# A change to a kernel

A Trainium2 kernel in Tile. Each change is traced through the code before it is run; then its result is given, and at the end why.

## The inputs

From the reference program:

~~~python
D_MODEL = 1024
BATCH = 1
SEQ = 1024
DEPTH = 1
PLE_DIM = 256
D_FF = 2816
FFN_RES_WEIGHT = 0.5
NORM_EPS = 1e-6
Q_BLOCK = 128
MLA_HEADS = 8
MLA_NOPE = 64
MLA_ROPE = 32
MLA_QK = MLA_NOPE + MLA_ROPE
MLA_V = 64
Q_LORA = 384
KV_LORA = 256
ROPE_BASE = 10000.0
SB_HEADS = 8
SB_HEAD_DIM = 64
SB_WIDTH = SB_HEADS * SB_HEAD_DIM
MLA_WIDTH = MLA_HEADS * MLA_V
COL_CQ = Q_LORA
COL_CKV = KV_LORA
COL_KROPE = MLA_ROPE
COL_SB = 3 * SB_WIDTH
COL_GATES = 2 * D_MODEL
IN_COLS = COL_CQ + COL_CKV + COL_KROPE + COL_SB + COL_GATES
SPLITS = list(np.cumsum([COL_CQ, COL_CKV, COL_KROPE, COL_SB])[:])
kernel_name = "hybrid_mla_stickbreaking_macaron_ple"
_drawn_inputs = setup_inputs
def setup_inputs(seed: int = 0) -> dict:
    key = jax.random.key(seed)
    ks = iter(jax.random.split(key, 32))
    f32 = jnp.float32
    def w(shape, fan_in):
        return jax.random.normal(next(ks), (DEPTH,) + shape, f32) * fan_in ** -0.5
    def gain(n):
        return 1.0 + 0.02 * jax.random.normal(next(ks), (DEPTH, n), f32)
    x = jax.random.normal(next(ks), (BATCH, SEQ, D_MODEL), f32)
    p = jax.random.normal(next(ks), (DEPTH, BATCH, SEQ, PLE_DIM), f32)
    offset = jax.random.randint(next(ks), (BATCH, 1), 0, 1024, dtype=jnp.int32)
    positions = offset + jnp.arange(SEQ, dtype=jnp.int32)[None, :]
    return {
        "x": x,
        "p": p,
        "positions": positions,
        "ffn1_norm": gain(D_MODEL),
        "ffn1_w_in": w((D_MODEL, 2 * D_FF), D_MODEL),
        "ffn1_w_out": w((D_FF, D_MODEL), D_FF),
        "mix_norm": gain(D_MODEL),
        "w_in": w((D_MODEL, IN_COLS), D_MODEL),
        "q_latent_norm": gain(Q_LORA),
        "w_q_up": w((Q_LORA, MLA_HEADS * MLA_QK), Q_LORA),
        "kv_latent_norm": gain(KV_LORA),
        "w_kv_up": w((KV_LORA, MLA_HEADS * (MLA_NOPE + MLA_V)), KV_LORA),
        "q_head_norm": gain(MLA_QK),
        "k_head_norm": gain(MLA_QK),
        "w_branch_mla": w((MLA_WIDTH, D_MODEL), MLA_WIDTH),
        "w_branch_sb": w((SB_WIDTH, D_MODEL), SB_WIDTH),
        "w_out": w((D_MODEL, D_MODEL), D_MODEL),
        "ffn2_norm": gain(D_MODEL),
        "ffn2_w_in": w((D_MODEL, 2 * D_FF), D_MODEL),
        "ffn2_w_out": w((D_FF, D_MODEL), D_FF),
        "ple_norm": gain(D_MODEL),
        "w_ple_gate": w((D_MODEL, D_MODEL), D_MODEL),
        "w_ple_proj": w((PLE_DIM, D_MODEL), PLE_DIM),
    }
def setup_inputs(seed=0):
    import zlib
    import numpy as np
    out = dict(_drawn_inputs(seed))
    spreads = {}
    factors = {'ffn1_norm': 7.431,
     'mix_norm': 7.003,
     'q_latent_norm': 8.0,
     'kv_latent_norm': 8.0,
     'q_head_norm': 8.0,
     'k_head_norm': 8.0,
     'ffn2_norm': 21.882,
     'ple_norm': 200.0,
     'w_ple_gate': 30.992,
     'p': 8.0,
     'w_ple_proj': 8.0}
    for name, (base, spread) in spreads.items():
        noise = np.random.default_rng([zlib.crc32(name.encode()), seed]).standard_normal(out[name].shape)
        drawn = base * np.exp(spread * noise) if base else spread * noise
        out[name] = __import__('jax').numpy.asarray(drawn.astype(out[name].dtype))
    for name, factor in factors.items():
        out[name] = (out[name] * factor).astype(out[name].dtype)
    return out
~~~

## The kernel

This version passes the check below. Parts that the changes do not touch are left out, as marked.

~~~python
import math
from contextlib import ExitStack
import numpy as np
import concourse.bass as bass
import concourse.tile as tile
from concourse import mybir
from concourse.masks import make_identity
from concourse._compat import with_exitstack
F32 = mybir.dt.float32
F32R = mybir.dt.float32r
BF16 = mybir.dt.bfloat16
I32 = mybir.dt.int32
AF = mybir.ActivationFunctionType
ALU = mybir.AluOpType
AX = mybir.AxisListType
P = 128
S = 1024
DM = 1024
NT = S // P
KT = DM // P
DFF = 2816
NF = DFF // P
PLE = 256
H = 8
NOPE = 64
ROPE = 32
QK = 96
DV = 64
QL = 384
KVL = 256
SBW = 512
C_SBQ = QL + KVL + ROPE
C_SBK = C_SBQ + SBW
C_SBV = C_SBK + SBW
C_G = C_SBV + SBW
EPS = 1e-6
NEG = -1e30
HI, LO = 0, 1
RES = 0.0
@with_exitstack
def hybrid_layer_kernel(
    ctx: ExitStack, tc: tile.TileContext,
    x, p, positions, ffn1_norm, ffn1_w_in, ffn1_w_out, mix_norm, w_in,
    q_latent_norm, w_q_up, kv_latent_norm, w_kv_up, q_head_norm, k_head_norm,
    w_branch_mla, w_branch_sb, w_out, ffn2_norm, ffn2_w_in, ffn2_w_out,
    ple_norm, w_ple_gate, w_ple_proj, out,
):
    nc = tc.nc
    x, out = x[0], out[0]
    p = p[0, 0]
    (ffn1_w_in, ffn1_w_out, w_in, w_q_up, w_kv_up, w_branch_mla, w_branch_sb, w_out,
     ffn2_w_in, ffn2_w_out, w_ple_gate, w_ple_proj) = (
        w[0] for w in (ffn1_w_in, ffn1_w_out, w_in, w_q_up, w_kv_up, w_branch_mla,
                       w_branch_sb, w_out, ffn2_w_in, ffn2_w_out, w_ple_gate, w_ple_proj))
    const = ctx.enter_context(tc.tile_pool(name="const", bufs=1))
    upool = ctx.enter_context(tc.tile_pool(name="u", bufs=4))
    rawp = ctx.enter_context(tc.tile_pool(name="raw", bufs=3))
    dpool = ctx.enter_context(tc.tile_pool(name="d", bufs=6))
    small = ctx.enter_context(tc.tile_pool(name="small", bufs=4))
    dram = ctx.enter_context(tc.tile_pool(name="dram", bufs=1, space=bass.MemoryType.DRAM))
    psA = ctx.enter_context(tc.tile_pool(name="psA", bufs=2, space=bass.MemoryType.PSUM))
    psT = ctx.enter_context(tc.tile_pool(name="psT", bufs=4, space=bass.MemoryType.PSUM))
    def phase(stack, name, bufs=1):
        return stack.enter_context(tc.tile_pool(name=name, bufs=bufs, reuse_waits="tile"))
    def acc_tile():
        return psA.tile([P, 1024], F32, tag="A", name="A")
    def bank():
        return psT.tile([P, 512], F32, tag="T", name="T")
    ident = const.tile([P, P], F32, name="ident")
    make_identity(nc, ident)
    identb = const.tile([P, P], BF16, name="identb")
    nc.vector.tensor_copy(identb, ident)
    maskf = const.tile([P, P], F32, name="maskf")
    mask_mla = const.tile([P, P], BF16, name="mask_mla")
    mask_sb = const.tile([P, P], BF16, name="mask_sb")
    for m, op in ((mask_mla, ALU.is_ge), (mask_sb, ALU.is_gt)):
        nc.gpsimd.memset(maskf, 0.0)
        nc.gpsimd.affine_select(out=maskf, in_=maskf, compare_op=op, fill=NEG, base=0,
                                pattern=[[-1, P]], channel_multiplier=1)
        nc.vector.tensor_copy(m, maskf)
    warm = bank()
    for _ in range(24):
        nc.tensor.transpose(warm[:, :P], ident, ident)
    mhalf = const.tile([P, 8], F32, name="mhalf")
    nc.vector.memset(mhalf, -0.5)
    h_spill = dram.tile([S, DM], F32, name="h_spill")
    sbq_d = dram.tile([H, 2, 64, S], F32, name="sbq_d")
    sbk_d = dram.tile([H, 2, 64, S], F32, name="sbk_d")
    sbv_d = dram.tile([H, S, P], F32, name="sbv_d")
    q_d = dram.tile([H, QK, 2, S], F32, name="q_d")
    k_d = dram.tile([H, QK, 2, S], F32, name="k_d")
    v_d = dram.tile([H, S, P], F32, name="v_d")
    gate_d = dram.tile([2 * KT, P, S], F32, name="gate_d")
    msb_d = dram.tile([KT, P, S], F32, name="msb_d")
    pp_d = dram.tile([S, DM], F32, name="pp_d")
    def new_d(dtype=F32R):
        return dpool.tile([P, 2, 1024], dtype, tag="D", name="D")
    def load_split(parts, n):
        raw = rawp.tile([P, 1024], F32, tag="raw", name="raw")
        for c0, src in parts:
            a, b = src.shape[1], src.shape[2]
            nc.sync.dma_start(out=raw[:, c0:c0 + a * b].rearrange("p (a b) -> p a b", a=a), in_=src)
        d = new_d()
        nc.scalar.copy(d[:, HI, :n], raw[:, :n])
        nc.gpsimd.tensor_sub(d[:, LO, :n], raw[:, :n], d[:, HI, :n].bitcast(F32))
        return d
    def w_cols(w, c0):
        d = load_split([(0, w[:, c0:c0 + P].rearrange("(k q) c -> q k c", q=P))], 1024)
        return d.rearrange("q l (k c) -> q l k c", k=KT)
    def w_rows(w, r0, c0, n, k=1):
        d = load_split([(0, w[r0:r0 + k * P, c0:c0 + n].rearrange("(k q) c -> q k c", q=P))], k * n)
        return d[:, :, :k * n].rearrange("q l (k c) -> q l k c", k=k)
    pe = {"t": 0.0, "busy": False}
    later = []
    def tick(ns):
        pe["t"] += ns
        if pe["busy"]:
            return
        pe["busy"] = True
        while later and later[0][0] <= pe["t"]:
            later.pop(0)[2]()
        pe["busy"] = False
    def defer(ns, key, fn):
        later.append((pe["t"] + ns, key, fn))
        later.sort(key=lambda e: e[0])
    def need(key):
        mine = [e for e in later if e[1] == key]
        for e in mine:
            later.remove(e)
        for e in mine:
            e[2]()
    def mm(ps, lhs, rhs, start, stop):
        nc.tensor.matmul(ps, lhs, rhs, start=start, stop=stop)
        tick(max(107.0, 0.4219 * ps.shape[-1]))
    def transpose(ps, src):
        nc.tensor.transpose(ps, src, ident)
        tick(107.0)
    def mm3(ps, lh, ll, rh, rl, start, stop):
        mm(ps, lh, rh, start, False)
        mm(ps, lh, rl, False, False)
        mm(ps, ll, rh, False, stop)
    def rsqrt_mean(ss, n, cols=1, add=None):
        r = small.tile([P, 8], F32, tag="r", name="r")
        if add is not None:
            nc.gpsimd.tensor_scalar(r[:, :cols], ss, add, 1.0 / n, op0=ALU.add, op1=ALU.mult)
            nc.gpsimd.tensor_scalar(r[:, :cols], r[:, :cols], EPS, None, op0=ALU.add)
        else:
            nc.gpsimd.tensor_scalar(r[:, :cols], ss, 1.0 / n, EPS, op0=ALU.mult, op1=ALU.add)
        nc.gpsimd.tensor_tensor(r[:, :cols], r[:, :cols], mhalf[:, :cols], op=ALU.pow)
        return r
    def bcast_row(pool, v, n):
        g = pool.tile([P, n], F32, tag="gbc", name="gbc", bufs=1)
        nc.sync.dma_start(out=g[:, :n], in_=v.partition_broadcast(P))
        return g
    def split_psum(hi, lo, ps):
        nc.scalar.copy(hi, ps)
        nc.vector.tensor_sub(lo, ps, hi.bitcast(F32))
    def new_u():
        return [[upool.tile([P, KT, 512], F32R, tag="u", name="u") for _ in range(2)] for _ in range(2)]
    def norm_tile(pool, u, h, t, g, wait=9500.0):
        un = pool.tile([P, 1024], F32, tag="un", name="un", bufs=3)
        ss = small.tile([P, 8], F32, tag="ss", name="ss")
        nc.scalar.activation(un, h[:, t, :], AF.Square, accum_out=ss[:, 0:1])
        r = rsqrt_mean(ss[:, 0:1], DM)
        nc.vector.scalar_tensor_tensor(un, h[:, t, :], r[:, 0:1], g, op0=ALU.mult, op1=ALU.mult)
        half, c = t // 4, (t % 4) * P
        def transposed():
            for b in range(2):
                ps = bank()
                for j in range(4):
                    transpose(ps[:, j * P:(j + 1) * P], un[:, (4 * b + j) * P:(4 * b + j + 1) * P])
                split_psum(u[half][HI][:, 4 * b:4 * b + 4, c:c + P], u[half][LO][:, 4 * b:4 * b + 4, c:c + P],
                           ps.rearrange("q (j c) -> q j c", j=4))
        defer(wait, (id(u), half), transposed)
    def proj_cols(ps, d, u, half, k0=0, kn=KT):
        need((id(u), half))
        for k in range(kn):
            mm3(ps, d[:, HI, k], d[:, LO, k], u[half][HI][:, k0 + k], u[half][LO][:, k0 + k],
                k == 0, k == kn - 1)
    def down_chunk(h, hid, dw, scale):
        n = len(hid)
        for t in range(NT):
            for c in range(2):
                ps = bank()
                for j in range(n):
                    tok = slice(t * P, (t + 1) * P)
                    col = slice(c * 512, (c + 1) * 512)
                    mm3(ps, hid[j][:, HI, tok], hid[j][:, LO, tok], dw[j][:, HI, 0, col], dw[j][:, LO, 0, col],
                        j == 0, j == n - 1)
                hs = h[:, t, c * 512:(c + 1) * 512]
                if scale == 1.0:
                    nc.vector.tensor_add(hs, ps, hs)
                else:
                    nc.vector.scalar_tensor_tensor(hs, ps, scale, hs, op0=ALU.mult, op1=ALU.add)
            yield t
    def split_hidden(hid, c, m):
        nc.scalar.copy(hid[:, HI, c], m)
        nc.gpsimd.tensor_sub(hid[:, LO, c], m, hid[:, HI, c].bitcast(F32))
    def chunked(pool, h, n, up, wo, scale, after):
        load, compute = up
        def rows(f0):
            return [w_rows(wo, (f0 + j) * P, 0, 1024) for j in range(2)]
        def down(hids, dw, last=False):
            for t in down_chunk(h, hids, dw, scale):
                if last:
                    after(t)
        d0, d1 = load(0), load(1)
        hids = [compute(0, d0), compute(1, d1)]
        for f in range(0, n - 4, 2):
            d0 = load(f + 2)
            dw = rows(f)
            d1 = load(f + 3)
            nxt = [compute(f + 2, d0)]
            down(hids, dw)
            nxt.append(compute(f + 3, d1))
            hids = nxt
        d0, d1 = load(n - 2), load(n - 1)
        dw = rows(n - 4)
        hids.append(compute(n - 2, d0))
        dw += rows(n - 2)
        hids.append(compute(n - 1, d1))
        down(hids, dw, last=True)
    def ffn(pool, h, u, wi, wo, after):
        def load(f):
            return w_cols(wi, f * P), w_cols(wi, DFF + f * P)
        def up(f, d):
            da, db = d
            hid = pool.tile([P, 2, S], F32R, tag="hid", name="hid", bufs=4)
            for half in range(2):
                ps = acc_tile()
                proj_cols(ps[:, :512], da, u, half)
                proj_cols(ps[:, 512:], db, u, half)
                sg = hp.tile([P, 2, 512], F32, tag="un", name="sg", bufs=3)
                nc.scalar.activation(sg[:, 0], ps[:, :512], AF.Silu)
                nc.vector.tensor_mul(sg[:, 1], ps[:, 512:], sg[:, 0])
                split_hidden(hid, slice(half * 512, (half + 1) * 512), sg[:, 1])
            return hid
        chunked(pool, h, NF, (load, up), wo, 0.5, after)
    st_h = ExitStack()
    hp = phase(st_h, "h")
    h = hp.tile([P, NT, DM], F32, name="h")
    st = ExitStack()
    fp = phase(st, "ffn1", 2)
    praw = fp.tile([P, NT, PLE], F32, tag="hid", name="praw", bufs=4)
    pt_ = [fp.tile([P, 2, S], F32R, tag="hid", name="pT", bufs=4) for _ in range(2)]
    def load_p(b):
        nc.sync.dma_start(out=praw[:, 4 * b:4 * b + 4], in_=p[b * 512:(b + 1) * 512, :].rearrange("(t q) c -> q t c", q=P))
    dp_ = [w_rows(w_ple_proj, 0, 0, 512, 2)]
    load_p(0)
    load_p(1)
    dp_.append(w_rows(w_ple_proj, 0, 512, 512, 2))
    u = new_u()
    for t in range(NT):
        nc.sync.dma_start(out=h[:, t, :], in_=x[t * P:(t + 1) * P, :])
        if t == 0:
            g1 = bcast_row(hp, ffn1_norm, DM)
    for b in range(2):
        for k in range(2):
            tp = bank()
            for j in range(4):
                transpose(tp[:, j * P:(j + 1) * P], praw[:, 4 * b + j, k * P:(k + 1) * P])
            split_psum(pt_[k][:, HI, b * 512:(b + 1) * 512], pt_[k][:, LO, b * 512:(b + 1) * 512], tp)
    for c in range(2):
        col = slice(c * 512, (c + 1) * 512)
        for t in range(NT):
            b, tok = t // 4, slice(t * P, (t + 1) * P)
            if t % 4 == 0:
                po = fp.tile([P, 4, 512], F32, tag="hid", name="po", bufs=4)
            ps = bank()
            for k in range(2):
                mm3(ps, pt_[k][:, HI, tok], pt_[k][:, LO, tok], dp_[c][:, HI, k], dp_[c][:, LO, k], k == 0, k == 1)
            nc.scalar.copy(po[:, t % 4], ps)
            if t % 4 == 3:
                nc.sync.dma_start(out=pp_d[b * 512:(b + 1) * 512, col].rearrange("(t q) c -> q t c", q=P), in_=po)
            n = c * NT + t
            if n >= 4 and n % 2 == 0:
                norm_tile(hp, u, h, n // 2 - 2, g1, 3500.0)
    for t in range(6, NT):
        norm_tile(hp, u, h, t, g1, 2500.0 * (t - 5))
    um = new_u()
    gm = bcast_row(hp, mix_norm, DM)
    def after1(t):
        norm_tile(hp, um, h, t, gm)
        nc.sync.dma_start(out=h_spill[t * P:(t + 1) * P, :], in_=h[:, t, :])
    ffn(fp, h, u, ffn1_w_in, ffn1_w_out, after1)
    st.close()
    u = um
    def branch_w(w, ct):
        d = load_split([(0, w[:, ct * P:(ct + 1) * P].rearrange("(k q) c -> q k c", q=P))], 512)
        return d[:, :, :512].rearrange("q l (k c) -> q l k c", k=4)
    def load_row(src, i):
        gt = rawp.tile([P, 1024], F32, tag="raw", name="gt")
        nc.sync.dma_start(out=gt, in_=src[i])
        return gt
    def branch_mm(ps, d, o, tk):
        for k in range(4):
            mm3(ps, d[:, HI, k], d[:, LO, k], o[HI][:, k, tk], o[LO][:, k, tk], k == 0, k == 3)
    def gates():
        nxt = w_cols(w_in, C_G)
        for gi in range(2 * KT):
            d = nxt
            if gi + 1 < 2 * KT:
                nxt = w_cols(w_in, C_G + (gi + 1) * P)
            go = rawp.tile([P, 1024], F32, tag="raw", name="gate")
            for half in range(2):
                ps = bank()
                for k in range(KT):
                    mm3(ps, d[:, HI, k], d[:, LO, k], u[half][HI][:, k], u[half][LO][:, k], k == 0, k == KT - 1)
                    yield
                nc.scalar.activation(go[:, half * 512:(half + 1) * 512], ps, AF.Sigmoid)
            nc.sync.dma_start(out=gate_d[gi], in_=go)
    def branches_sb(first):
        nxt = first
        for ct in range(KT):
            d = nxt
            if ct + 1 < KT:
                nxt = branch_w(w_branch_sb, ct + 1)
            gt = load_row(gate_d, KT + ct)
            bt = rawp.tile([P, 1024], F32, tag="raw", name="bt")
            for half in range(2):
                tk = slice(half * 512, (half + 1) * 512)
                ps = bank()
                for k in range(4):
                    mm3(ps, d[:, HI, k], d[:, LO, k], o_t[1][HI][:, k, tk], o_t[1][LO][:, k, tk], k == 0, k == 3)
                    yield
                nc.scalar.copy(bt[:, tk], ps)
                nc.gpsimd.tensor_mul(bt[:, tk], bt[:, tk], gt[:, tk])
            nc.sync.dma_start(out=msb_d[ct], in_=bt)
    filler = [gates()]
    left = [16 * 48 * 216.0]
    o_t = []
    pairs = []
    def fill(ns):
        t0 = pe["t"]
        while pe["t"] < t0 + ns:
            if next(filler[0], filler) is filler:
                break
        left[0] -= pe["t"] - t0
    st = ExitStack()
    m0 = phase(st, "mix0")
    for dst, base in ((sbq_d, C_SBQ), (sbk_d, C_SBK)):
        for c2 in range(2):
            ds = [w_cols(w_in, base + (2 * c2 + j) * P) for j in range(2)]
            for half in range(2):
                for j2 in range(2):
                    ct = 2 * c2 + j2
                    ps = bank()
                    proj_cols(ps, ds[j2], u, half)
                    ev = m0.tile([P, 2, 512], F32R, tag="ev", name="ev", bufs=2)
                    split_psum(ev[:, HI], ev[:, LO], ps)
                    for j in range(2):
                        nc.sync.dma_start(out=dst[2 * ct + j, :, :, half * 512:(half + 1) * 512]
                                          .rearrange("l q n -> q l n"), in_=ev[64 * j:64 * j + 64].bitcast(F32))
    st.close()
    st_h.close()
    st = ExitStack()
    mp = phase(st, "mix")
    cq_t = mp.tile([P, 2, 3, S], F32R, name="cq_t")
    ckv_t = mp.tile([P, 2, 2, S], F32R, name="ckv_t")
    pos_i = mp.tile([P, NT], I32, name="pos_i")
    nc.sync.dma_start(out=pos_i, in_=positions.rearrange("o (t q) -> q (o t)", q=P))
    pos_f = mp.tile([P, NT], F32, name="pos_f")
    nc.vector.tensor_copy(pos_f, pos_i)
    inv = mp.tile([P, 16], F32, name="inv")
    inv_freq = np.float32(10000.0) ** (-np.arange(0, ROPE, 2, dtype=np.float32) / np.float32(ROPE))
    for j in range(16):
        nc.vector.memset(inv[:, j:j + 1], float(inv_freq[j]))
    ang = mp.tile([P, NT, 16], F32, name="ang")
# ... lines 369 to 371 left out
    p1 = 3217.0 / 512.0
# ... lines 373 to 376 left out
    red = mp.tile([P, NT, 16], F32, name="red")
    nc.vector.tensor_copy(red, ang)
    for i, unit in enumerate((2.0 ** 20, 2.0 ** 10, 1.0)):
        kq = mp.tile([P, NT, 16], F32, name=f"kq{i}")
# ... lines 381 to 393 left out
    sin_t = mp.tile([P, NT, 16], F32, name="sin_t")
    cos_t = mp.tile([P, NT, 16], F32, name="cos_t")
    nc.scalar.activation(sin_t, red, AF.Sin)
    nc.scalar.activation(cos_t, red, AF.Sin, scale=0.5)
    nc.vector.tensor_mul(cos_t, cos_t, cos_t)
    nc.vector.tensor_scalar(cos_t, cos_t, -2.0, 1.0, op0=ALU.mult, op1=ALU.add)
    gq = mp.tile([P, ROPE], F32, name="gq")
    gk = mp.tile([P, ROPE], F32, name="gk")
# ... lines 402 to 404 left out
    for g in (gq, gk):
        ct_ = mp.tile([P, NT, 2, 16], F32, name=f"ctab{len(tabs)}")
        st_ = mp.tile([P, NT, 2, 16], F32, name=f"stab{len(tabs)}")
# ... lines 408 to 415 left out
    qsc = mp.tile([P, 1], F32, name="qsc")
    ksc = mp.tile([P, 1], F32, name="ksc")
# ... lines 418 to 422 left out
    krope = mp.tile([P, NT, 2, 16], F32, name="krope")
    sskr = mp.tile([P, NT], F32, name="sskr")
    def latent(c0, n, kper, dstT, gain, rope):
        nb = n // P
        width = n + (ROPE if rope else 0)
        ds = []
# ... lines 429 to 435 left out
        for t in range(NT):
# ... lines 437 to 441 left out
            cn = mp.tile([P, 768], F32, tag="qs", name="cn", bufs=3)
            ss = small.tile([P, 8], F32, tag="ss", name="ss")
# ... lines 444 to 450 left out
            def transposed(cn=cn, t=t):
                tp = bank()
                for j in range(nb):
                    transpose(tp[:, j * P:(j + 1) * P], cn[:, j * P:(j + 1) * P])
                split_psum(dstT[:, HI, :, t * P:(t + 1) * P], dstT[:, LO, :, t * P:(t + 1) * P],
                           tp[:, :n].rearrange("q (j c) -> q j c", j=nb))
# ... lines 457 to 459 left out
    t13 = mp.tile([P, NT, 2, 16], F32, name="t13")
    krot = mp.tile([P, NT, 2, 16], F32, name="krot")
# ... lines 462 to 464 left out
    def store_v(dst, t, ps):
        vt = mp.tile([P, H, P], F32R, tag="vt", name="vt", bufs=1)
        split_psum(vt[:, :, :DV], vt[:, :, DV:], ps)
        nc.sync.dma_start(out=dst[:, t * P:(t + 1) * P, :].rearrange("h q c -> q h c"), in_=vt.bitcast(F32))
    dv = [w_rows(w_in, 2 * j * P, C_SBV, SBW, 2) for j in range(4)]
    for t in range(NT):
        half, c = t // 4, (t % 4) * P
        ps = bank()
# ... lines 473 to 476 left out
    def store_heads(dst, src, t, sc):
        for b in range(2):
            tp = bank()
            for j in range(4):
                transpose(tp[:QK, j * P:(j + 1) * P], src[:, 4 * b + j, :])
            ev = mp.tile([P, 2, 512], F32R, tag="ev", name="ev", bufs=2)
            nc.scalar.activation(ev[:QK, HI], tp[:QK], AF.Copy, scale=sc[:QK, 0:1])
            nc.vector.scalar_tensor_tensor(ev[:QK, LO], tp[:QK], sc[:QK, 0:1], ev[:QK, HI].bitcast(F32),
                                           op0=ALU.mult, op1=ALU.subtract)
            for l in range(2):
                nc.sync.dma_start(out=dst[4 * b:4 * b + 4, :, l, t * P:(t + 1) * P].rearrange("h q n -> q h n"),
                                  in_=ev[:QK, l].bitcast(F32).rearrange("q (h n) -> q h n", h=4))
# ... lines 489 to 491 left out
    for t in range(NT):
        tok = slice(t * P, (t + 1) * P)
        ps = acc_tile()
# ... lines 495 to 500 left out
        qs = mp.tile([P, H, QK], F32, tag="qs", name="qs", bufs=3)
        qsf = qs.rearrange("q (a h) c -> q a (h c)", a=2)
        nc.scalar.copy(qsf, ps3)
        sq = mp.tile([P, H, QK], F32, tag="sq", name="sq", bufs=1)
        nc.scalar.activation(sq.rearrange("q (a h) c -> q a (h c)", a=2), ps3, AF.Square)
        ss = small.tile([P, 8], F32, tag="ss", name="ss")
        nc.vector.tensor_reduce(ss, sq, axis=AX.X, op=ALU.add)
        r = rsqrt_mean(ss, QK, H)
        xr = qs[:, :, NOPE:].rearrange("q h (a b) -> q h a b", a=2)
        ta = mp.tile([P, H, 2, 16], F32, tag="ta", name="ta", bufs=1)
        tb = mp.tile([P, H, 2, 16], F32, tag="tb", name="tb", bufs=1)
# ... lines 512 to 516 left out
        nc.vector.tensor_tensor(qs, qs, r.unsqueeze(2).to_broadcast([P, H, QK]), op=ALU.mult)
# ... lines 518 to 521 left out
    for t in range(NT):
        tok = slice(t * P, (t + 1) * P)
        ps = acc_tile()
# ... lines 525 to 530 left out
        kn = mp.tile([P, H, QK], F32, tag="qs", name="kn", bufs=3)
        nc.scalar.copy(kn[:, :, :NOPE], pv[:, :, :NOPE])
        sq = mp.tile([P, H, NOPE], F32, tag="sq", name="sq", bufs=1)
        nc.scalar.activation(sq, pv[:, :, :NOPE], AF.Square)
        ss = small.tile([P, 8], F32, tag="ss", name="ss")
        nc.vector.tensor_reduce(ss, sq, axis=AX.X, op=ALU.add)
# ... lines 537 to 547 left out
    st = ExitStack()
    ap = phase(st, "attn")
    def av_steps(head, ch, pts, vt, mla):
        acc = []
        def trans(kp):
            tp = bank()
            diag = kp == ch
            blocks = [(0, 0, 0), (0, 1, 128), (1, 1, 256)] if diag else \
                     [(0, 0, 0), (0, 1, 128), (1, 0, 256), (1, 1, 384)]
            w = 384 if diag else 512
            for a, b, c0 in blocks:
                k0 = (2 * kp + a) * P
                transpose(tp[:, c0:c0 + P], pts[b][:, k0:k0 + P])
            pt = ap.tile([P, 2, 512], F32R, tag="pt", name="pt", bufs=4)
            split_psum(pt[:, HI, :w], pt[:, LO, :w], tp[:, :w])
            return pt
        def accum(kp, pt):
# ... lines 565 to 579 left out
            tmp = ap.tile([P, 256], F32, tag="otmp", name="otmp", bufs=1)
            nc.scalar.copy(tmp[mine], av[other, :256])
            if head % 2 == 0 and ch == 0:
                pairs.append(ap.tile([P, S], F32, tag="op", name="op", bufs=4))
# ... lines 584 to 588 left out
        return [(lambda kp=kp: trans(kp), lambda pt, kp=kp: accum(kp, pt)) for kp in range(ch + 1)]
    def split_o(dst, pair, op, cs):
        nc.scalar.copy(dst[HI][:, pair, cs], op[:, cs])
        nc.gpsimd.tensor_sub(dst[LO][:, pair, cs], op[:, cs], dst[HI][:, pair, cs].bitcast(F32))
    def ptile(L):
        if L <= 512:
            return ap.tile([P, 2, 512], F32, tag="p1", name="p1", bufs=3)
        return new_d(F32)
    def load_rows(src):
        r = ap.tile([P, S], F32R, tag="hd", name="hd", bufs=9)
        for p0, rows in src:
            nc.gpsimd.dma_start(out=r[p0:p0 + rows.shape[0]], in_=rows)
        return r
    def load_v(src, head):
        vt = ap.tile([P, NT, P], F32R, tag="hd", name="hv", bufs=9)
        nc.gpsimd.dma_start(out=vt, in_=src[head].rearrange("(k q) c -> q k c", q=P))
        return vt
    def sb_load(head):
        q = load_rows([(0, sbq_d[head].rearrange("l q n -> (l q) n"))])
        kh, kl = (load_rows([(0, sbk_d[head, l]), (64, sbk_d[head, l])]) for l in range(2))
        return q, kh, kl, load_v(sbv_d, head)
    def blocks(L):
        return [(c0, min(L, c0 + 512)) for c0 in range(0, L, 512)]
    def sb_products(hd, i, ps):
        q, kh, kl, _ = hd
        L = (i + 1) * P
        for c0, c1 in blocks(L):
            mm(ps[:, c0:c1], q[:, i * P:L], kh[:, c0:c1], True, False)
            mm(ps[:, c0:c1], q[:, i * P:L], kl[:, c0:c1], False, c1 < L)
        mm(ps[:, i * P:L], identb, mask_sb, False, True)
    def sb_probs(i, ps, pair):
        sc = 1.0 / math.sqrt(64)
        L = (i + 1) * P
        om, be = pair[0][:, i % 2], pair[1][:, i % 2]
        nc.scalar.activation(om[:, :L], ps[:, :L], AF.Sigmoid, scale=-sc)
        nc.scalar.activation(be[:, :L], ps[:, :L], AF.Sigmoid, scale=sc)
        rev = om[:, :L][:, ::-1]
        nc.vector.tensor_tensor_scan(rev, rev, rev, 1.0, op0=ALU.mult, op1=ALU.bypass)
        nc.vector.tensor_mul(be[:, :L - 1], be[:, :L - 1], om[:, 1:L])
        return be
    def mla_load(head):
        q = [load_rows([(0, q_d[head, :, l, :])]) for l in range(2)]
        k = [load_rows([(0, k_d[head, :, l, :])]) for l in range(2)]
        return q, k, None, load_v(v_d, head)
    def mla_products(hd, i, ps):
        q, k, _, _ = hd
        L = (i + 1) * P
        for c0, c1 in blocks(L):
            mm3(ps[:, c0:c1], q[HI][:QK, i * P:L], q[LO][:QK, i * P:L], k[HI][:QK, c0:c1], k[LO][:QK, c0:c1],
                True, c1 < L)
        mm(ps[:, i * P:L], identb, mask_mla, False, True)
    def mla_probs(i, ps, pair):
        L = (i + 1) * P
        mx = small.tile([P, 8], F32, tag="mx", name="mx")
        nc.vector.tensor_reduce(mx[:, 0:1], ps[:, :L], axis=AX.X, op=ALU.max, negate=True)
        pr = pair[0][:, i % 2]
        nc.scalar.activation(pr[:, :L], ps[:, :L], AF.Exp, bias=mx[:, 0:1], accum_out=mx[:, 1:2])
        nc.vector.reciprocal(mx[:, 2:3], mx[:, 1:2])
        nc.vector.tensor_scalar_mul(pr[:, :L], pr[:, :L], mx[:, 2:3])
        return pr
# ... lines 649 to 652 left out
    def head_of(m, hd):
        if (m, hd) not in loaded and hd < H:
            loaded[m, hd] = (mla_load if m else sb_load)(hd)
        return loaded.get((m, hd))
    def scores(m, hd, idx):
        ch = idx[0] // 2
        if (m, hd, ch) not in shared:
            shared[m, hd, ch] = [ptile(256 * (ch + 1)) for _ in range(2 - m)]
        one = acc_tile() if ch < 2 else None
        pss = [one[:, 512 * (i % 2):512 * (i % 2) + 512] if ch < 2 else acc_tile() for i in idx]
        for i, ps in zip(idx, pss):
            (mla_products if m else sb_products)(head_of(m, hd), i, ps)
        for i, ps in zip(idx, pss):
            probs[m, hd, i] = (mla_probs if m else sb_probs)(i, ps, shared[m, hd, ch])
    def start_mla():
        first = branch_w(w_branch_sb, 0)
        fill(1e9)
        for b in range(2):
            o_t.append([upool.tile([P, 4, S], F32R, tag="u", name="oT") for _ in range(2)])
        for j in range(4):
            split_o(o_t[1], j, pairs[j], slice(0, S))
        filler[0] = branches_sb(first)
        left[0] = KT * 24 * 216.0
# ... lines 676 to 681 left out
    def run_av():
        pt, ac = queue.pop(0)
        ac(pt)
    steps_left = 80
    for n, (m, hd, un) in enumerate(units):
        if (m, hd, un) == (1, 0, 0):
            while queue:
                run_av()
            start_mla()
            steps_left = 80
        todo = []
        if n + 1 < len(units):
            m2, hd2, un2 = units[n + 1]
            todo = []
            for c in unit_ch[un2]:
                both = (2 * c, 2 * c + 1)
                todo += [(m2, hd2, ix) for ix in ([both] if m2 or c < 2 else [both[:1], both[1:]])]
        if un == 1:
            head_of(m, hd + 1) if hd + 1 < H else head_of(m + 1, 0) if m == 0 else None
        steps = []
        for c in unit_ch[un]:
            steps += av_steps(hd, c, [probs.pop((m, hd, 2 * c + a)) for a in range(2)], head_of(m, hd)[3], m == 1)
        for k, (tr, ac) in enumerate(steps):
            t0 = pe["t"]
            take = -(-len(todo) // (len(steps) - k))
            pt = tr()
            for x_ in todo[:take]:
                scores(*x_)
            todo = todo[take:]
            queue.append((pt, ac))
            if len(queue) > 2:
                run_av()
            goal = (2400.0, 1600.0)[m]
            steps_left = max(1, steps_left - 1)
            if m == 0 or left[0] > RES or (hd == H - 1 and un > 0):
                fill(t0 + goal - pe["t"])
    while queue:
        fill(2000.0)
        run_av()
    fill(1e9)
    st.close()
    st_h = ExitStack()
    hp = phase(st_h, "h2")
    h = hp.tile([P, NT, DM], F32, name="h2")
    st = ExitStack()
    fp = phase(st, "ffn2", 2)
    for t in range(NT):
        nc.sync.dma_start(out=h[:, t, :], in_=h_spill[t * P:(t + 1) * P, :])
    u2 = []
    gmt = [None]
    def merge_up(ct, d):
        if ct % 2 == 0:
            if ct == 0:
                gmt[0] = [new_d(F32) for _ in range(2)]
            else:
                both = upool.tile([P, 2, 2, S], F32, tag="u", name="gm")
                gmt[0] = [both[:, b] for b in range(2)]
            for b, src in enumerate((gate_d, msb_d)):
                nc.sync.dma_start(out=gmt[0][b], in_=src[ct:ct + 2].rearrange("a q n -> q a n"))
        gt, mt = gmt[0][0][:, ct % 2], gmt[0][1][:, ct % 2]
        hid = fp.tile([P, 2, S], F32R, tag="hid", name="hid", bufs=4)
        for half in range(2):
            tk = slice(half * 512, (half + 1) * 512)
            ps = bank()
            branch_mm(ps, d, o_t[0], tk)
            m = hp.tile([P, 512], F32, tag="un", name="m", bufs=3)
            nc.vector.tensor_mul(m, ps, gt[:, tk])
            nc.vector.tensor_add(m, m, mt[:, tk])
            split_hidden(hid, tk, m)
        return hid
    def after2(t):
        if not u2:
            u2.extend(new_u())
        norm_tile(hp, u2, h, t, g2)
    g2 = bcast_row(hp, ffn2_norm, DM)
    chunked(fp, h, KT, (lambda ct: branch_w(w_branch_mla, ct), merge_up), w_out, 1.0, after2)
    u3 = new_u()
    g3 = bcast_row(hp, ple_norm, DM)
    ffn(fp, h, u2, ffn2_w_in, ffn2_w_out, lambda t: norm_tile(hp, u3, h, t, g3))
    st.close()
    st = ExitStack()
    ep = phase(st, "ple", 2)
    for c in range(2):
        col = slice(c * 512, (c + 1) * 512)
        dg = [w_rows(w_ple_gate, 2 * j * P, c * 512, 512, 2) for j in range(4)]
        for t in range(NT):
            half, tc0 = t // 4, (t % 4) * P
            pp = ep.tile([P, 512], F32, tag="pp", name="pp", bufs=3)
            nc.sync.dma_start(out=pp, in_=pp_d[t * P:(t + 1) * P, col])
            need((id(u3), half))
            ps = acc_tile()
            for k in range(KT):
                mm3(ps[:, :512], u3[half][HI][:, k, tc0:tc0 + P], u3[half][LO][:, k, tc0:tc0 + P],
                    dg[k // 2][:, HI, k % 2], dg[k // 2][:, LO, k % 2], k == 0, k == KT - 1)
            sg = ep.tile([P, 512], F32, tag="sg", name="sg", bufs=2)
            nc.scalar.activation(sg, ps[:, :512], AF.Sigmoid)
            nc.vector.tensor_mul(sg, sg, pp)
            hs = h[:, t, col]
            nc.vector.tensor_add(hs, hs, sg)
            nc.sync.dma_start(out=out[t * P:(t + 1) * P, col], in_=hs)
    st.close()
    st_h.close()
_INS = ["x", "p", "positions", "ffn1_norm", "ffn1_w_in", "ffn1_w_out", "mix_norm", "w_in",
        "q_latent_norm", "w_q_up", "kv_latent_norm", "w_kv_up", "q_head_norm", "k_head_norm",
        "w_branch_mla", "w_branch_sb", "w_out", "ffn2_norm", "ffn2_w_in", "ffn2_w_out",
        "ple_norm", "w_ple_gate", "w_ple_proj"]
_OUTS = [((1, S, DM), "float32")]
def kernel(**inputs):
    import concourse.bacc as _bacc
    from concourse.bass_utils import run_bass_kernel_spmd as _run
    nc = _bacc.Bacc("TRN2", target_bir_lowering=False, num_devices=1)
    arrays, args = {}, []
    for name in _INS:
        a = np.ascontiguousarray(inputs[name])
        arrays[f"in_{name}_dram"] = a
        args.append(nc.dram_tensor(f"in_{name}_dram", a.shape, mybir.dt.from_np(a.dtype),
                                   kind="ExternalInput").ap())
    for i, (shape, dtype) in enumerate(_OUTS):
        args.append(nc.dram_tensor(f"out_{i}_dram", shape, mybir.dt.from_np(np.dtype(dtype)),
                                   kind="ExternalOutput").ap())
    with tile.TileContext(nc, schedule_with_timeline_sim=True) as tc, \
            tc.manual_schedule(engines={mybir.EngineType.PE}):
        hybrid_layer_kernel(tc, *args)
# ... lines 805 to 807 left out
~~~

## The check

Each version is built for the chip and then run in the instruction-level simulator with its race detector on. The run must end, and the outputs must be finite and agree with the reference within bounds. A version can fail by a data race, a semaphore race, a deadlock, NaN or inf, wrong values, a read of memory that it has not written, or a refusal by the build. The simulator fills memory that was never written with NaN and refuses most reads of bytes that still belong to an earlier tile. Tile gives a tile its slot at its first write; tiles of one tag take their slots in the order in which the code first writes them, while other ready work may be reordered; a deadlock over slots is found when the kernel is built. The race detector takes semaphore waits and drains, with what follows from them, as order. Queue order serves between TensorE's matmuls and transposes, except in the row-tile case below; on another engine it does not order a compute instruction's write after an earlier compute instruction's read, whatever the distance. It also counts as data races, when nothing orders them, two engines on one PSUM bank and 32-partition quadrant, reads included; two matmuls from different row tiles of one tiling mode into one bank and quadrant; and two Pool instructions in which different Q7 cores both read or both write the same 16 partitions, the cores being counted from each operand's start partition. A wait on an engine's compute instruction covers its earlier compute instructions. Most reads of SBUF or PSUM bytes last written under another tensor's name are refused, padding included.

## Change 1, to the kernel above

~~~diff
--- before.py
+++ after.py
@@ -54,14 +54,16 @@
                        w_branch_sb, w_out, ffn2_w_in, ffn2_w_out, w_ple_gate, w_ple_proj))
     const = ctx.enter_context(tc.tile_pool(name="const", bufs=1))
     upool = ctx.enter_context(tc.tile_pool(name="u", bufs=4))
-    rawp = ctx.enter_context(tc.tile_pool(name="raw", bufs=3))
-    dpool = ctx.enter_context(tc.tile_pool(name="d", bufs=6))
     small = ctx.enter_context(tc.tile_pool(name="small", bufs=4))
     dram = ctx.enter_context(tc.tile_pool(name="dram", bufs=1, space=bass.MemoryType.DRAM))
     psA = ctx.enter_context(tc.tile_pool(name="psA", bufs=2, space=bass.MemoryType.PSUM))
     psT = ctx.enter_context(tc.tile_pool(name="psT", bufs=4, space=bass.MemoryType.PSUM))
-    def phase(stack, name, bufs=1):
-        return stack.enter_context(tc.tile_pool(name=name, bufs=bufs, reuse_waits="tile"))
+    def phase(stack, name, bufs=1, side="left"):
+        return stack.enter_context(tc.tile_pool(name=name, bufs=bufs, side=side, reuse_waits="tile"))
+    pool_of = {}
+    def weight_pools(stack, name, raws, ds):
+        pool_of["raw"] = phase(stack, "raw" + name, raws)
+        pool_of["d"] = phase(stack, "d" + name, ds)
     def acc_tile():
         return psA.tile([P, 1024], F32, tag="A", name="A")
     def bank():
@@ -94,9 +96,9 @@
     msb_d = dram.tile([KT, P, S], F32, name="msb_d")
     pp_d = dram.tile([S, DM], F32, name="pp_d")
     def new_d(dtype=F32R):
-        return dpool.tile([P, 2, 1024], dtype, tag="D", name="D")
+        return pool_of["d"].tile([P, 2, 1024], dtype, tag="D", name="D")
     def load_split(parts, n):
-        raw = rawp.tile([P, 1024], F32, tag="raw", name="raw")
+        raw = pool_of["raw"].tile([P, 1024], F32, tag="raw", name="raw")
         for c0, src in parts:
             a, b = src.shape[1], src.shape[2]
             nc.sync.dma_start(out=raw[:, c0:c0 + a * b].rearrange("p (a b) -> p a b", a=a), in_=src)
@@ -220,27 +222,166 @@
         dw += rows(n - 2)
         hids.append(compute(n - 1, d1))
         down(hids, dw, last=True)
-    def ffn(pool, h, u, wi, wo, after):
+    A_OF = {1: "a11", 2: "a12", 3: "s4", 4: "a22", 5: "s1", 6: "s2", 7: "s3"}
+    def new_u7(extra):
+        t = {}
+        for n, name in enumerate(("a11", "a12", "a22", "s1", "s2", "s3", "s4")):
+            pool = upool if n < 4 else extra
+            t[name] = pool.tile([P, 2, 4, 512], F32R, tag="u" if n < 4 else "ux", name="u7")
+        return t
+    def normed(pool, src, g, bufs=4):
+        un = pool.tile([P, 1024], F32, tag="un7" if bufs == 4 else "un", name="un", bufs=bufs)
+        ss = small.tile([P, 8], F32, tag="ss", name="ss")
+        nc.scalar.activation(un, src, AF.Square, accum_out=ss[:, 0:1])
+        r = rsqrt_mean(ss[:, 0:1], DM)
+        nc.vector.scalar_tensor_tensor(un, src, r[:, 0:1], g, op0=ALU.mult, op1=ALU.mult)
+        return un
+    def norm_pair(pool, u7, t, un0, un1, wait):
+        cols = slice(t * P, (t + 1) * P)
+        def put(name, src, eng):
+            nc.scalar.copy(u7[name][:, HI, :, cols], src)
+            eng.tensor_sub(u7[name][:, LO, :, cols], src, u7[name][:, HI, :, cols].bitcast(F32))
+        def block(un, b):
+            ps = bank()
+            for j in range(4):
+                transpose(ps[:, j * P:(j + 1) * P], un[:, (4 * b + j) * P:(4 * b + j + 1) * P])
+            return ps.rearrange("q (j c) -> q j c", j=4)
+        def tmp(name):
+            return pool.tile([P, 4, P], F32, tag="nsum", name=name, bufs=4)
+        def transposed():
+            x22 = block(un1, 1)
+            put("a22", x22, nc.vector)
+            s1, s2, s3, s4 = (tmp(n) for n in ("s1", "s2", "s3", "s4"))
+            nc.scalar.copy(s1, x22)
+            x21 = block(un1, 0)
+            nc.vector.tensor_add(s1, x21, s1)
+            nc.scalar.copy(s3, x21)
+            put("s1", s1, nc.gpsimd)
+            x11 = block(un0, 0)
+            nc.vector.tensor_sub(s2, s1, x11)
+            nc.vector.tensor_sub(s3, x11, s3)
+            put("a11", x11, nc.vector)
+            put("s2", s2, nc.gpsimd)
+            put("s3", s3, nc.gpsimd)
+            x12 = block(un0, 1)
+            nc.vector.tensor_sub(s4, x12, s2)
+            put("a12", x12, nc.vector)
+            put("s4", s4, nc.gpsimd)
+        defer(wait, ("u7", id(u7)), transposed)
+    def left_operands(pool, extra, uT):
+        a11, a12, a21, a22 = (uT[r][:, 4 * c:4 * c + 4] for r in range(2) for c in range(2))
+        u7 = {}
+        def put(name, p, tag, src, eng):
+            u7[name] = p.tile([P, 2, 4, 512], F32R, tag=tag, name="u7")
+            nc.scalar.copy(u7[name][:, HI], src)
+            eng.tensor_sub(u7[name][:, LO], src, u7[name][:, HI].bitcast(F32))
+        s1, s2, s3, s4 = (pool.tile([P, 4, 512], F32, name=f"s{i}") for i in range(1, 5))
+        put("a11", upool, "u", a11, nc.vector)
+        nc.vector.tensor_add(s1, a21, a22)
+        nc.vector.tensor_sub(s2, s1, a11)
+        put("s2", upool, "u", s2, nc.gpsimd)
+        put("s1", extra, "ux", s1, nc.vector)
+        put("a12", extra, "ux", a12, nc.gpsimd)
+        nc.vector.tensor_sub(s3, a11, a21)
+        nc.vector.tensor_sub(s4, a12, s2)
+        put("a22", extra, "ux", a22, nc.vector)
+        put("s3", upool, "u", s3, nc.gpsimd)
+        put("s4", upool, "u", s4, nc.vector)
+        return u7
+    def ffn_up(pool, u7, wi, hid_d):
         def load(f):
-            return w_cols(wi, f * P), w_cols(wi, DFF + f * P)
-        def up(f, d):
-            da, db = d
-            hid = pool.tile([P, 2, S], F32R, tag="hid", name="hid", bufs=4)
-            for half in range(2):
-                ps = acc_tile()
-                proj_cols(ps[:, :512], da, u, half)
-                proj_cols(ps[:, 512:], db, u, half)
-                sg = hp.tile([P, 2, 512], F32, tag="un", name="sg", bufs=3)
-                nc.scalar.activation(sg[:, 0], ps[:, :512], AF.Silu)
-                nc.vector.tensor_mul(sg[:, 1], ps[:, 512:], sg[:, 0])
-                split_hidden(hid, slice(half * 512, (half + 1) * 512), sg[:, 1])
-            return hid
-        chunked(pool, h, NF, (load, up), wo, 0.5, after)
-    st_h = ExitStack()
-    hp = phase(st_h, "h")
-    h = hp.tile([P, NT, DM], F32, name="h")
-    st = ExitStack()
-    fp = phase(st, "ffn1", 2)
+            raws = []
+            for c0 in (f * P, DFF + f * P):
+                raw = pool.tile([P, KT, P], F32, tag="wraw", name="wraw", bufs=3)
+                nc.sync.dma_start(out=raw, in_=wi[:, c0:c0 + P].rearrange("(k q) c -> q k c", q=P))
+                raws.append(raw)
+            ra, rb = raws
+            b11, b21, b12, b22 = ra[:, :4], ra[:, 4:], rb[:, :4], rb[:, 4:]
+            ts = pool.tile([P, 4, 4, P], F32, tag="ts", name="ts", bufs=1)
+            nc.vector.tensor_sub(ts[:, 0], b12, b11)
+            nc.vector.tensor_sub(ts[:, 1], b22, ts[:, 0])
+            nc.vector.tensor_sub(ts[:, 2], b22, b12)
+            nc.vector.tensor_sub(ts[:, 3], ts[:, 1], b21)
+            out = {}
+            def split(tag, src, n, bufs):
+                d = pool.tile([P, 2, n, 4, P], F32R, tag=tag, name=tag, bufs=bufs)
+                nc.scalar.copy(d[:, HI], src)
+                nc.gpsimd.tensor_sub(d[:, LO], src, d[:, HI].bitcast(F32))
+                return d
+            d = split("wa", ra.rearrange("q (n k) c -> q n k c", n=2), 2, 2)
+            out[1], out[2] = d[:, :, 0], d[:, :, 1]
+            for h2 in range(2):
+                d = split("wt", ts[:, 2 * h2:2 * h2 + 2], 2, 3)
+                for j, i in enumerate(((5, 6), (7, 4))[h2]):
+                    out[i] = d[:, :, j]
+            d = split("wb", b22.unsqueeze(1), 1, 2)
+            out[3] = d[:, :, 0]
+            return out
+        def prod(ps, i, w, start, stop):
+            a, b = u7[A_OF[i]], w[i]
+            for k in range(4):
+                for n, (l, r) in enumerate(((HI, HI), (HI, LO), (LO, HI))):
+                    nc.tensor.matmul(ps, b[:, l, k], a[:, r, k], start=start and k == n == 0,
+                                     stop=stop and k == 3 and n == 2, skip_group_check=True)
+                    tick(0.4434 * 512)
+        def tmp(name, bufs=2):
+            return pool.tile([P, 512], F32, tag=name, name=name, bufs=bufs)
+        need(("u7", id(u7)))
+        nxt = load(0)
+        for f in range(NF):
+            w = nxt
+            if f + 1 < NF:
+                nxt = load(f + 1)
+            if f % 2 == 0:
+                X, Y, Z, W = (bank() for _ in range(4))
+            else:
+                xy, zw = acc_tile(), acc_tile()
+                X, Y, Z, W = xy[:, :512], xy[:, 512:], zw[:, :512], zw[:, 512:]
+            hid = pool.tile([P, S], F32, tag="hidf", name="hidf", bufs=2)
+            p1, p5, u2, u3 = (tmp(n, 1) for n in ("p1", "p5", "u2", "u3"))
+            sg = tmp("sg")
+            c12 = hid[:, :512]
+            prod(X, 1, w, True, True)
+            nc.scalar.copy(p1, X)
+            prod(Y, 6, w, True, True)
+            nc.vector.tensor_add(u2, Y, p1)
+            prod(Z, 5, w, True, True)
+            nc.scalar.copy(p5, Z)
+            prod(X, 2, w, False, True)
+            nc.scalar.activation(sg, X, AF.Silu)
+            prod(Y, 7, w, False, True)
+            nc.vector.tensor_add(u3, Y, p1)
+            prod(Z, 3, w, False, True)
+            nc.vector.tensor_add(c12, Z, u2)
+            nc.vector.tensor_mul(hid[:, :512], c12, sg)
+            prod(W, 4, w, True, True)
+            c21, sg = tmp("c21", 1), tmp("sg")
+            nc.vector.tensor_sub(c21, u3, W)
+            nc.scalar.activation(sg, c21, AF.Silu)
+            nc.vector.tensor_add(u3, u3, p5)
+            nc.vector.tensor_mul(hid[:, 512:], u3, sg)
+            nc.sync.dma_start(out=hid_d[f], in_=hid)
+    def ffn_down(h, hid_d, wo, scale, after):
+        def load(f):
+            pair = [load_split([(0, hid_d[f].unsqueeze(1))], 1024), w_rows(wo, f * P, 0, 1024)]
+            return pair
+        groups = [(f, f + 1) for f in range(0, NF - 4, 2)] + [tuple(range(NF - 4, NF))]
+        ready = [load(f) for f in groups[0]]
+        for n, g in enumerate(groups):
+            cur = ready
+            if n + 1 < len(groups):
+                ready = [load(f) for f in groups[n + 1][:2]]
+            cur += [load(f) for f in g[len(cur):]]
+            last = n + 1 == len(groups)
+            for t in down_chunk(h, [c[0] for c in cur], [c[1] for c in cur], scale):
+                if last:
+                    after(t)
+    hid_d = dram.tile([NF, P, S], F32, name="hid_d")
+    st_u = ExitStack()
+    ux = phase(st_u, "ux1", 3)
+    st = ExitStack()
+    weight_pools(st, "in1", 2, 2)
+    fp = phase(st, "in1", 2)
     praw = fp.tile([P, NT, PLE], F32, tag="hid", name="praw", bufs=4)
     pt_ = [fp.tile([P, 2, S], F32R, tag="hid", name="pT", bufs=4) for _ in range(2)]
     def load_p(b):
@@ -249,11 +390,14 @@
     load_p(0)
     load_p(1)
     dp_.append(w_rows(w_ple_proj, 0, 512, 512, 2))
-    u = new_u()
-    for t in range(NT):
-        nc.sync.dma_start(out=h[:, t, :], in_=x[t * P:(t + 1) * P, :])
-        if t == 0:
-            g1 = bcast_row(hp, ffn1_norm, DM)
+    u = new_u7(ux)
+    g1 = bcast_row(fp, ffn1_norm, DM)
+    uns = {}
+    def norm_x(n):
+        t = (n // 2) + 4 * (n % 2)
+        xt = fp.tile([P, DM], F32, tag="xt", name="xt", bufs=2)
+        nc.sync.dma_start(out=xt, in_=x[t * P:(t + 1) * P, :])
+        uns[t] = normed(fp, xt, g1)
     for b in range(2):
         for k in range(2):
             tp = bank()
@@ -266,30 +410,45 @@
             b, tok = t // 4, slice(t * P, (t + 1) * P)
             if t % 4 == 0:
                 po = fp.tile([P, 4, 512], F32, tag="hid", name="po", bufs=4)
-            ps = bank()
+            ps = acc_tile()[:, :512]
             for k in range(2):
                 mm3(ps, pt_[k][:, HI, tok], pt_[k][:, LO, tok], dp_[c][:, HI, k], dp_[c][:, LO, k], k == 0, k == 1)
             nc.scalar.copy(po[:, t % 4], ps)
             if t % 4 == 3:
                 nc.sync.dma_start(out=pp_d[b * 512:(b + 1) * 512, col].rearrange("(t q) c -> q t c", q=P), in_=po)
             n = c * NT + t
-            if n >= 4 and n % 2 == 0:
-                norm_tile(hp, u, h, n // 2 - 2, g1, 3500.0)
-    for t in range(6, NT):
-        norm_tile(hp, u, h, t, g1, 2500.0 * (t - 5))
+            if n % 2 == 0:
+                norm_x(n // 2)
+                if n % 4 == 2:
+                    norm_pair(fp, u, n // 4, uns[n // 4], uns[n // 4 + 4], 3500.0)
+    need(("u7", id(u)))
+    st.close()
+    st = ExitStack()
+    ffn_up(phase(st, "up1", 2), u, ffn1_w_in, hid_d)
+    st.close()
+    st_u.close()
+    st_h = ExitStack()
+    hp = phase(st_h, "h", 1, "right")
+    h = hp.tile([P, NT, DM], F32, name="h")
+    for t in range(NT):
+        nc.sync.dma_start(out=h[:, t, :], in_=x[t * P:(t + 1) * P, :])
     um = new_u()
     gm = bcast_row(hp, mix_norm, DM)
     def after1(t):
         norm_tile(hp, um, h, t, gm)
         nc.sync.dma_start(out=h_spill[t * P:(t + 1) * P, :], in_=h[:, t, :])
-    ffn(fp, h, u, ffn1_w_in, ffn1_w_out, after1)
+    st = ExitStack()
+    weight_pools(st, "down1", 3, 9)
+    ffn_down(h, hid_d, ffn1_w_out, 0.5, after1)
     st.close()
     u = um
+    st_w = ExitStack()
+    weight_pools(st_w, "mix", 3, 6)
     def branch_w(w, ct):
         d = load_split([(0, w[:, ct * P:(ct + 1) * P].rearrange("(k q) c -> q k c", q=P))], 512)
         return d[:, :, :512].rearrange("q l (k c) -> q l k c", k=4)
     def load_row(src, i):
-        gt = rawp.tile([P, 1024], F32, tag="raw", name="gt")
+        gt = pool_of["raw"].tile([P, 1024], F32, tag="raw", name="gt")
         nc.sync.dma_start(out=gt, in_=src[i])
         return gt
     def branch_mm(ps, d, o, tk):
@@ -301,7 +460,7 @@
             d = nxt
             if gi + 1 < 2 * KT:
                 nxt = w_cols(w_in, C_G + (gi + 1) * P)
-            go = rawp.tile([P, 1024], F32, tag="raw", name="gate")
+            go = pool_of["raw"].tile([P, 1024], F32, tag="raw", name="gate")
             for half in range(2):
                 ps = bank()
                 for k in range(KT):
@@ -316,7 +475,7 @@
             if ct + 1 < KT:
                 nxt = branch_w(w_branch_sb, ct + 1)
             gt = load_row(gate_d, KT + ct)
-            bt = rawp.tile([P, 1024], F32, tag="raw", name="bt")
+            bt = pool_of["raw"].tile([P, 1024], F32, tag="raw", name="bt")
             for half in range(2):
                 tk = slice(half * 512, (half + 1) * 512)
                 ps = bank()
@@ -724,7 +883,7 @@
     hp = phase(st_h, "h2")
     h = hp.tile([P, NT, DM], F32, name="h2")
     st = ExitStack()
-    fp = phase(st, "ffn2", 2)
+    fp = phase(st, "merge", 2)
     for t in range(NT):
         nc.sync.dma_start(out=h[:, t, :], in_=h_spill[t * P:(t + 1) * P, :])
     u2 = []
@@ -751,15 +910,46 @@
         return hid
     def after2(t):
         if not u2:
-            u2.extend(new_u())
-        norm_tile(hp, u2, h, t, g2)
+            u2.extend(upool.tile([P, KT, 512], F32, tag="u", name="uT") for _ in range(2))
+        nc.sync.dma_start(out=h_spill[t * P:(t + 1) * P, :], in_=h[:, t, :])
+        un = normed(hp, h[:, t, :], g2, 3)
+        half, c = t // 4, (t % 4) * P
+        def transposed():
+            for b in range(2):
+                ps = bank()
+                for j in range(4):
+                    transpose(ps[:, j * P:(j + 1) * P], un[:, (4 * b + j) * P:(4 * b + j + 1) * P])
+                to = u2[half][:, 4 * b:4 * b + 4, c:c + P]
+                (nc.vector.tensor_copy if b else nc.scalar.copy)(to, ps.rearrange("q (j c) -> q j c", j=4))
+        defer(9500.0, "uT", transposed)
     g2 = bcast_row(hp, ffn2_norm, DM)
     chunked(fp, h, KT, (lambda ct: branch_w(w_branch_mla, ct), merge_up), w_out, 1.0, after2)
+    need("uT")
+    st.close()
+    st_h.close()
+    st_w.close()
+    st_u = ExitStack()
+    ux = phase(st_u, "ux2", 3)
+    st = ExitStack()
+    u7 = left_operands(phase(st, "prep"), ux, u2)
+    st.close()
+    st = ExitStack()
+    ffn_up(phase(st, "up2", 2), u7, ffn2_w_in, hid_d)
+    st.close()
+    st_u.close()
+    st_h = ExitStack()
+    hp = phase(st_h, "h3", 1, "right")
+    h = hp.tile([P, NT, DM], F32, name="h3")
+    for t in range(NT):
+        nc.sync.dma_start(out=h[:, t, :], in_=h_spill[t * P:(t + 1) * P, :])
     u3 = new_u()
     g3 = bcast_row(hp, ple_norm, DM)
-    ffn(fp, h, u2, ffn2_w_in, ffn2_w_out, lambda t: norm_tile(hp, u3, h, t, g3))
-    st.close()
-    st = ExitStack()
+    st = ExitStack()
+    weight_pools(st, "down2", 3, 9)
+    ffn_down(h, hid_d, ffn2_w_out, 0.5, lambda t: norm_tile(hp, u3, h, t, g3))
+    st.close()
+    st = ExitStack()
+    weight_pools(st, "ple", 3, 6)
     ep = phase(st, "ple", 2)
     for c in range(2):
         col = slice(c * 512, (c + 1) * 512)
~~~

### Trace

1. Hunks in order.
   - The fixed `rawp`/`dpool` give way to `weight_pools`; `phase` gains `side`. `new_d` and `load_split` read `pool_of`.
   - `ffn` is replaced by `new_u7`, `normed`, `norm_pair`, `left_operands`, `ffn_up` (tags `wraw`, `ts`, `wa`, `wt`, `wb`, `hidf`, `p1`, `p5`, `u2`, `u3`, `sg`, `c21`; all 8 PSUM banks), and `ffn_down`, with DRAM `hid_d`.
   - The input phase norms x through `xt`/`un7`; pp matmuls move to `acc_tile`.
   - `h` is loaded late on the right side; the mix pools are 3 and 6.
   - `after2` spills h and keeps a plain transpose in two `u` slots. Then come `prep`, `up2`, `h3`, `down2` and the ple pools.

2. Algebra. Is the seven-product scheme right? A side: s1=A21+A22, s2=s1-A11, s3=A11-A21, s4=A12-s2. Weight side: `ts` 0 is B12-B11, 1 is B22-ts0, 2 is B22-B12, 3 is ts1-B21. `((5, 6), (7, 4))` gives T1, T2, T3, T4 to products 5, 6, 7, 4, and `A_OF` pairs them with s1, s2, s3, a22. C11=P1+P2 (X); u2=P6+P1; u3=P6+P7+P1; c12=P5+P3+u2; c21=u3-P4; last is u3+p5. These are the Winograd forms. B11/B21 are the gate columns and B12/B22 the up columns, so SiLU falls on C11 and C21, as required.

3. PSUM accumulation. `prod(X, 2, w, False, True)` starts without `start`. Could the bits be clear? The Trainium skill's PSUM page says a stop flag leaves the bits set until the next start write in that bank. X, Y, Z, W each own a bank: four T tiles at even f, two halves of each two-bank A tile at odd f. No other start falls between products 1 and 2, and `need` has emptied `later` before the loop. ACT and DVE reads between (`scalar.copy(p1, X)`, then the PE write) are same-tile dependencies on one bank, which Tile makes wait. On the hardware a read in mid group is allowed once synchronised.

4. Token pairing. n=0: `norm_x(0)` gives t=0. n=2: t=4, then `norm_pair` 0 with uns 0 and 4. n=6: t=1 and 5. n=14: t=3 and 7. `block(un1, 1)` is A22, `block(un1, 0)` A21, `block(un0, 0)` A11, `block(un0, 1)` A12. `s2` reads the summed s1; `s3` is x11 minus the x21 copy. Pool gets only SBUF sources in `put`; PSUM sources go through vector, one PSUM input each.

5. Does `un7` (4 slots) deadlock? Each n spends about 6*216=1296 ns. Pair 0, deferred at n=2 by 3500, fires near n=5; tile 2 is allocated at n=8. Pair 1 from n=6 fires near n=9; tile 3 comes at n=12. The old readers are therefore already in the PE order. The `nsum` four tiles belong to one pair, and its readers follow in the same call. The four transposes take four T slots, with pp in A. No circular wait.

6. Bytes, input phase. `u` 65536; `ux1` 49152; raw 8192; d 16384; fp: hid 32768, gbc 4096, xt 8192, un7 16384, nsum 8192, together 69632; const 512+256+512+256+256+32=1824; small 3*4*32=384. Total 211104 against about 212,800 (about 208 KiB). It fits by about 1,700. For comparison, the printed attention tiles of the passing code sum to 65536+12288+49152+2208+82944=212128, so the limit is no lower than that.

7. Bytes, `up1`/`up2`. wraw 12288, ts 8192, wa 16384, wt 24576, wb 8192, hidf 8192, four temporaries 8192, sg 4096, c21 2048: 92160. With u, ux, const and small: 209056. Fits. down1: 65536+2208+12288+73728+49152=202912. merge: 65536+2208+61440+49152+32768=211104. Fits. PSUM remains 8 banks.

8. `wt` with 3 slots and two per load. At f=0: slots 0, 1. Load 1 takes 2 and then slot 0, free once products 6 and 5 of f=0 finish. Those need only w of f=0 and the readers of X/Y/Z, none of which need load 1. Load 2 is written after products of f=0 and takes slots of f=0 and f=1. Middle and last trips repeat it; f=21 loads nothing. `wraw` slot reuse waits on splits and on the subtractions into `ts`; `ts` waits on earlier splits, which wait on earlier products. Single `p1`..`u3` wait on the previous f's vector work. No cycle.

9. `ffn_down`. Groups: (0,1)..(16,17), then (18..21): all 22. Four d tiles per pair; current plus ready is 8 of 9; the last group needs 8 after the old four free up. `ready` is rebound before `cur +=`, so the list is not corrupted. `hid_d[f].unsqueeze(1)` is [128,1,1024] and fills raw entirely. `w_rows` keeps the k axis for `[:, HI, 0, col]`. The 0.5 scale is passed.

10. `u` slots in ffn2. u2 holds two; `a11` and `s2` take the other two. `s3` and `s4` need the uT slots: are all readers earlier? uT[0] is last read by `tensor_sub(s4, a12, s2)`, uT[1] by the a22 put, both before `put("s3"...)`. Extra holds s1, a12, a22, exactly 3. Do `s1`..`s4` in `prep` share a tag? Names differ, as `ctab0` and `ctab1` do in a one-buffer pool while both live in `tabs`; so tags follow names.

11. Who writes the moved reads? `h` is reloaded from x; `h3` from `h_spill`, rewritten per t by `after2` after the last h update; DRAM tiles are tracked. uT is complete after `need("uT")`: 8 tiles, both halves. `un` with 3 slots in `after2`: one t costs 8*3*216=5184 ns, so 9500 fires in under two tiles. `um` reuses the u7 slots after `ffn_up` ended.

12. Pool stacks. The left side closes merge, h2, then `st_w`; right `h` closes independently of `st_w`. A new pool over old bytes has `reuse_waits="tile"`. In every new tile the bytes read are written before the reads, and the DVE inputs there all start at partition 0.

13. Precision. Sums are formed in fp32 and split hi/lo, with three terms kept per product. The extra additions cost a few fp32 roundings, though the later gains are large.

14. Weighing: no fault survives. The riskiest points are the second `prod` onto X/Y/Z, closed by the bits staying set in an untouched bank, and the input phase's margin of about 1,700 bytes. Some doubt stays over `side` and `skip_group_check`, and over cancellation error. The forecast is a pass.

Verdict before the run: it passes the check (chance of passing: 83 in 100).

### Result

The version passed the check. It also gave the right result on a Trainium2 chip.

## Why change 1 passed

A near version was refused by the build:

~~~text
AssertionError: tensor_tensor: in0 and in1 cannot both be in PSUM; an instruction reads at most one non-scalar input from PSUM (copy one to SBUF first)
  line 142, in mm3: mm(ps, lh, rl, False, False)
  line 136, in mm: tick(max(107.0, 0.4219 * ps.shape[-1]))
  line 123, in tick: later.pop(0)[2]()
  line 256, in transposed: nc.vector.tensor_add(s1, x21, x22)
~~~

From that version to this one:

~~~diff
--- before.py
+++ after.py
@@ -253,10 +253,12 @@
             put("a22", x22, nc.vector)
             s1, s2, s3, s4 = (tmp(n) for n in ("s1", "s2", "s3", "s4"))
+            nc.scalar.copy(s1, x22)
             x21 = block(un1, 0)
-            nc.vector.tensor_add(s1, x21, x22)
+            nc.vector.tensor_add(s1, x21, s1)
+            nc.scalar.copy(s3, x21)
             put("s1", s1, nc.gpsimd)
             x11 = block(un0, 0)
             nc.vector.tensor_sub(s2, s1, x11)
-            nc.vector.tensor_sub(s3, x11, x21)
+            nc.vector.tensor_sub(s3, x11, s3)
             put("a11", x11, nc.vector)
             put("s2", s2, nc.gpsimd)
~~~

The place that could most easily have broken is the block arithmetic of `norm_pair`. `block(...)` returns a PSUM bank, and s1 and s3 each combine two such blocks. The near version wrote `nc.vector.tensor_add(s1, x21, x22)`, and the message names exactly that line: `in0 and in1 cannot both be in PSUM`. Its `tensor_sub(s3, x11, x21)` has the same form. The build stopped before reaching it, so its own refusal was not run.

This version first does `nc.scalar.copy(s1, x22)` and `nc.scalar.copy(s3, x21)`. Then `tensor_add(s1, x21, s1)` and `tensor_sub(s3, x11, s3)` have one PSUM and one SBUF input. The other PSUM reads also take one: `put` subtracts an SBUF tile, and s2 and s4 use s1 and s2 from SBUF. Pool gets only SBUF sources. In `ffn_up`, p1 and p5 are copied out first, so `tensor_add(u2, Y, p1)` and its kin are legal too.

The rule comes from the message. The Trainium skill's PSUM page agrees for VectorE and adds that the chip would read the second input as zeros without an error. Beyond that, the Winograd signs are right, the groups reopened with `prod(X, 2, w, False, True)` stay alone in their banks, and the largest totals formed for the new phases are 211104 of about 212,800 bytes.

The trace in hindsight. Step 4 decided it, with "one PSUM input each", though in few words: it mentions the x21 copy, but not `nc.scalar.copy(s1, x22)`, and does not say that these two copies are what make it true. Steps 2 and 3 close the algebra and the reopened groups. One sentence of step 9 is false: in the last group, the only one where `cur += ...` appends anything, `ready` is not rebound, so `cur` and `ready` are the same list; this is harmless because `ready` is not read again. Step 3's "No other start falls between products 1 and 2" holds only for the bank of X, since `prod(Y, 6, w, True, True)` and `prod(Z, 5, w, True, True)` start there in other banks. The sums of steps 6 and 7 recount to 211104, 209056, 202912 and 211104, and 8*3*216 is 5184. Step 10 inferred tags from names through `tabs`, whose filling lines are left out; the pass shows that the four `s` tiles of `prep` coexist. The result also settles the doubts over `side`, `skip_group_check` and the margin of about 1,700 bytes, and cancellation error for these inputs.

To carry over. When a change combines matmul or transpose results elementwise, list for each VectorE instruction which tensor inputs are still PSUM views, including ones returned by a helper, and check that at most one is.
